# A change to a kernel

A Trainium2 kernel in raw Bass. Each change is traced through the code before it is run; then its result is given, and at the end why.

## The inputs

From the reference program:

~~~python
D_MODEL = 1024
BATCH = 1
SEQ = 512
DEPTH = 1
CHUNK = 64
Q_BLOCK = 64
ROPE_THETA = 500000.0
EPS = 1e-6
A_HEADS = 8
A_HEAD_DIM = 64
A_WIDTH = A_HEADS * A_HEAD_DIM
IDX_HEADS = 16
IDX_DIM = 64
TOPK_MAX = 256
B_HEADS = 4
B_HEAD_DIM = 128
B_WIDTH = B_HEADS * B_HEAD_DIM
CONV_WIDTH = 4
IN_SIZES = (
    A_WIDTH, A_WIDTH, A_WIDTH, A_WIDTH,
    IDX_HEADS * IDX_DIM, IDX_DIM, IDX_HEADS,
    B_WIDTH, B_WIDTH, B_WIDTH, B_WIDTH, B_WIDTH,
    B_HEADS, B_HEADS,
    D_MODEL, D_MODEL,
)
N_IN = sum(IN_SIZES)
kernel_name = 'hybrid_dsa_mlstm_gated_merge'
_drawn_inputs = setup_inputs
def setup_inputs(seed: int = 0) -> dict:
    key = jax.random.key(seed)
    ks = jax.random.split(key, 12)
    f32 = jnp.float32
    x = jax.random.normal(ks[0], (BATCH, SEQ, D_MODEL), f32)
    norm_g = 1.0 + 0.05 * jax.random.normal(ks[1], (DEPTH, D_MODEL), f32)
    w_in = jax.random.normal(ks[2], (DEPTH, D_MODEL, N_IN), f32) * D_MODEL ** -0.5
    conv_w = jax.random.normal(ks[3], (DEPTH, CONV_WIDTH, 2 * B_WIDTH), f32) * CONV_WIDTH ** -0.5
    conv_b = 0.02 * jax.random.normal(ks[4], (DEPTH, 2 * B_WIDTH), f32)
    b_igate = 0.1 * jax.random.normal(ks[5], (DEPTH, B_HEADS), f32)
    b_fgate = 3.0 + 3.0 * jax.random.uniform(ks[6], (DEPTH, B_HEADS), f32)
    head_norm_g = 1.0 + 0.05 * jax.random.normal(ks[7], (DEPTH, B_WIDTH), f32)
    w_branch_a = jax.random.normal(ks[8], (DEPTH, A_WIDTH, D_MODEL), f32) * A_WIDTH ** -0.5
    w_branch_b = jax.random.normal(ks[9], (DEPTH, B_WIDTH, D_MODEL), f32) * B_WIDTH ** -0.5
    w_out = jax.random.normal(ks[10], (DEPTH, D_MODEL, D_MODEL), f32) * D_MODEL ** -0.5
    final_norm_g = 1.0 + 0.05 * jax.random.normal(ks[11], (D_MODEL,), f32)
    return {'x': x, 'norm_g': norm_g, 'w_in': w_in, 'conv_w': conv_w, 'conv_b': conv_b,
            'b_igate': b_igate, 'b_fgate': b_fgate, 'head_norm_g': head_norm_g,
            'w_branch_a': w_branch_a, 'w_branch_b': w_branch_b, 'w_out': w_out,
            'final_norm_g': final_norm_g}
def setup_inputs(seed=0):
    import zlib
    import numpy as np
    out = dict(_drawn_inputs(seed))
    spreads = {}
    factors = {'conv_b': 8.0, 'b_igate': 8.0, 'head_norm_g': 3.752}
    for name, (base, spread) in spreads.items():
        noise = np.random.default_rng([zlib.crc32(name.encode()), seed]).standard_normal(out[name].shape)
        drawn = base * np.exp(spread * noise) if base else spread * noise
        out[name] = __import__('jax').numpy.asarray(drawn.astype(out[name].dtype))
    for name, factor in factors.items():
        out[name] = (out[name] * factor).astype(out[name].dtype)
    return out
~~~

## The kernel

This version passes the check below. Parts that the changes do not touch are left out, as marked.

~~~python
from contextlib import ExitStack
import concourse.bass as bass
from concourse import mybir
ALU = mybir.AluOpType
ACT = mybir.ActivationFunctionType
F32 = mybir.dt.float32
F32R = mybir.dt.float32r
I32 = mybir.dt.int32
P = 128
D_MODEL = 1024
SEQ = 512
CHUNK = 64
EPS = 1e-6
A_HEADS, A_DIM = 8, 64
IDX_HEADS, IDX_DIM = 16, 64
LINE = 256
B_HEADS, B_DIM = 4, 128
CONV_WIDTH = 4
# ... lines 19 to 21 left out
ROWS = 64
HALF = ROT // 2
WIDTH = 512
TILES = SEQ // P
KT = D_MODEL // P
KW = WIDTH // P
# ... lines 28 to 37 left out
GROUPS = ("iq0", "iq1", "aq", "ak", "bq", "bk", "bv", "av", "bo", "bz", "az")
GROUP_COL = {"iq0": COL["iq"], "iq1": COL["iq"] + WIDTH, **{n: COL[n] for n in GROUPS[2:]}}
CHAN_GROUPS = ("bq", "bk")
TURNED = ("aq", "ak")
UNITS = [("small", 0)] + [(g, j) for g in GROUPS for j in ((3, 2, 1) if g in ("iq0", "iq1") else range(TILES))]
UNIT = {u: n for n, u in enumerate(UNITS)}
# ... lines 44 to 62 left out
ATTN = [(i, h) for h in range(A_HEADS) for i in range(TILES)]
PAIR = 2 * TILES
Q_HI, Q_LO = 3, 4
def first_quarter(g):
    return 4 * [u[0] for u in UNITS].index(g)
def score_place(s):
    return first_quarter("iq1") + 4 + (4 * s) // 5
def attn_place(s):
    return first_quarter("bo") + 7 + s
SPLIT_AT = {attn_place(TILES * h - 6) if h > 1 else first_quarter("bo") + 2 * h: h for h in range(A_HEADS)}
def plan():
    at = {}
    def put(p, *job):
        at.setdefault(p, []).append(job)
    first = {g: first_quarter(g) for g in GROUPS}
# ... lines 78 to 92 left out
    for h in range(B_HEADS):
# ... lines 94 to 99 left out
        put(p + 5, "pv_b", h, 1)
    put(first["bv"] + 2, "scales_in")
    put(first["bv"] + 6, "scales")
    for p in range(len(ATTN) + 4):
        q = attn_place(p)
        if p > PAIR and p % PAIR == 2:
            put(q, "pv_a", p // PAIR - 1)
        if 2 <= p < len(ATTN) + 2:
            put(q, "probs_chan", p - 2)
        if p < len(ATTN):
            put(q, "qk_a", p)
# ... lines 111 to 133 stand in the diff
        before[job] = last.get((ring, bank[job]))
        n[ring] += 1
# ... lines 136 to 143 stand in the diff
    start = score_place(IDX_HEADS - 1) + 1
    place = start
    for r in range(ROUNDS):
        at.setdefault(place, []).append((3, r))
        place += 4 if first_quarter("ak") <= place < first_quarter("bq") else 2
# ... lines 149 to 160 left out
def hybrid_kernel(nc, x, norm_g, w_in, conv_w, conv_b, b_igate, b_fgate, head_norm_g,
                  w_branch_a, w_branch_b, w_out, final_norm_g, ident_d, rope_d, out):
    ctx = ExitStack()
    with ctx:
        def sem(name):
            return ctx.enter_context(nc.semaphore(name))
# ... lines 167 to 171 left out
        def at(name, shape, dt, offset):
            return nc.alloc_sbuf_tensor_at(name, shape, dt, offset=offset)
# ... lines 174 to 181 left out
        z_e = zone(8192)
# ... lines 183 to 194 left out
        def const(name, shape, dt=F32):
            size = 4
            for n in shape[1:]:
                size *= n
            t = at(name, shape, dt, o[0])
            o[0] += (size + 31) // 32 * 32
# ... lines 201 to 206 stand in the diff
        conv_b_col = const("conv_b_col", [P, 2 * B_HEADS])
        gate_bias = const("gate_bias", [P, 2 * B_HEADS])
        sumsq = const("sumsq", [P, TILES])
# ... lines 210 to 220 left out
        neg_max = const("neg_max", [P, len(ATTN)])
        p_sum = const("p_sum", [P, len(ATTN)])
        p_rec = const("p_rec", [P, len(ATTN)])
# ... lines 224 to 228 left out
        b_mean_neg = const("b_mean_neg", [P, TILES, B_HEADS])
        out_sq = const("out_sq", [P, TILES, 3])
        out_ms = const("out_ms", [P, TILES])
# ... lines 232 to 237 stand in the diff
        sp = at("sp", [P, 2, SEQ], F32, z_a)
        k_tok = at("k_tok", [P, 2, TILES - 1, P], F32, z_a + 4096)
        state = at("state", [P, 2, TILES - 1, B_DIM + 1], F32, z_a + 7168 + LINE - 32)
# ... lines 241 to 244 left out
        oa_hi = at("oa_hi", [P, KW, SEQ], F32R, z_f)
        oa_lo = at("oa_lo", [P, KW, SEQ], F32R, z_f + 8192)
        gate_ring = [at("gate_ring0", [P, WIDTH], F32, z_a + 16384), at("gate_ring1", [P, WIDTH], F32, z_negm)]
# ... lines 248 to 275 left out
        gated = at("gated", [P, 2, WIDTH], F32, z_e)
# ... lines 277 to 283 left out
        ob_hi = at("ob_hi", [P, KW, SEQ], F32R, z_a)
        ob_lo = at("ob_lo", [P, KW, SEQ], F32R, z_a + 8192)
        v_b = at("v_b", [P, TILES, B_HEADS, B_DIM + 1], F32, z_g1 + LINE - 64)
        o_at = at("o_at", [P, KW, SEQ], F32, z_g1)
# ... lines 288 to 296 left out
        pj = [ctx.enter_context(nc.psum_tensor(f"pj{b}", [P, WIDTH], F32)) for b in range(2)]
        tr = [ctx.enter_context(nc.psum_tensor(f"tr{b}", [P, WIDTH], F32)) for b in range(2)]
        qb = [ctx.enter_context(nc.psum_tensor(f"qb{b}", [P, WIDTH], F32)) for b in range(2)]
        ob = [ctx.enter_context(nc.psum_tensor(f"ob{b}", [P, WIDTH], F32)) for b in range(2)]
# ... lines 301 to 351 left out
        q_lo_made = sem("q_lo_made")
        q_doubled = sem("q_doubled")
# ... lines 354 to 367 left out
        gate_t_made = sem("gate_t_made")
        bo_scaled = sem("bo_scaled")
        b_shift = sem("b_shift")
        zt_made = sem("zt_made")
        z_made = sem("z_made")
        probs_made = sem("probs_made")
# ... lines 374 to 383 stand in the diff
        q_lo_zeroed = sem("q_lo_zeroed")
        eps_made = sem("eps_made")
        sig_made = sem("sig_made")
# ... lines 387 to 441 left out
        def bank_of(job):
            return BANKS[RING_OF[job[0]]][BANK[job]]
        def wait_full(eng, job):
            eng.wait_ge(side_done, ORDER[job] + 1)
        def wait_read(eng, job):
# ... lines 447 to 468 left out
            elif kind == "qk_a":
                eng.wait_ge(z_made, job[1] + 1)
            elif kind == "probs_chan":
# ... lines 472 to 479 stand in the diff
            if u >= len(UNITS) + 2 * KT:
                eng.wait_ge(y_added, u - len(UNITS) - 2 * KT + 1)
            elif u >= len(UNITS):
                eng.wait_ge(sig_made, u - len(UNITS) + 1)
            elif UNITS[u] in STAGED:
                eng.wait_ge(rotated, STAGED.index(UNITS[u]) + 1)
            elif UNITS[u] in TURNS:
                eng.wait_ge(cos_made, TURNS.index(UNITS[u]) + 1)
            elif UNITS[u][0] in CHAN_GROUPS:
# ... lines 489 to 494 stand in the diff
                eng.wait_ge(unit_out, u + 1)
        def wait_slot_used(eng, n):
            if n < N_SMALL_SLOTS:
                eng.wait_ge(unit_full, 1)
            elif n < GATE0:
# ... lines 500 to 502 left out
                else:
                    eng.wait_ge(unit_full, max(u for u, v in enumerate(UNITS) if v[0] == GROUPS[g]) + 1)
            elif n < OUT0:
                c, q = divmod(n - GATE0, 3)
                if q < 2:
                    eng.wait_ge(unit_full, len(UNITS) + 2 * c + q + 1)
                else:
                    eng.wait_ge(branch_full, 2 * c + 2)
        def part(job, e):
            g, j = STAGED[job[1]]
            same, other = slice(e * A_DIM, (e + 1) * A_DIM), slice((1 - e) * A_DIM, (2 - e) * A_DIM)
            src = bank_of(job)[same, :].rearrange("p (b t) -> p b t", t=P)
            b0 = 0 if g == "iq0" else 4
            cols = slice((j - 1) * P, j * P)
            return src, iq_parts[same, e, b0:b0 + 4, cols], iq_parts[other, e, b0:b0 + 4, cols]
        def k_part(b, e):
            same, other = slice(e * A_DIM, (e + 1) * A_DIM), slice((1 - e) * A_DIM, (2 - e) * A_DIM)
            return tr[b % 2][same, :], k_chan[same, b, :], k_parts[same, e, b, :], k_parts[other, e, b, :]
        def turned_rows(g, b):
            return (q_a if g == "aq" else k_chan)[:, b, :]
        def turned_block(s):
            i, h = ATTN[s]
            if h % 2 == 0:
                return probs_t[:, 0:(i + 1) * SEQ].rearrange("p (j n) -> p j n", n=SEQ)[:, :, i * P:(i + 1) * P]
            first = (TILES - i) * SEQ
            return probs_t[:, first:first + (i + 1) * (SEQ + P)].rearrange("p (j n) -> p j n", n=SEQ + P)[:, :, 0:P]
# ... lines 529 to 534 stand in the diff
                return []
            n = group_slot(g) + 4
            if g in ("iq0", "iq1"):
                return {3: [n, n + 1], 2: [n + 2], 1: [n + 3]}[j]
            if g == "az":
                return [n + j] if j < 3 else []
            return [n + j]
        def slots_quarter(u):
            if u == UNIT[("iq0", 3)]:
                return 0
            return 1 if u + 1 < len(UNITS) and UNITS[u + 1][0] != UNITS[u][0] else -1
        @block.sync
        def _(sp):
# ... lines 548 to 551 left out
            for j in range(TILES):
                sp.dma_start(x_tok[:, j, :], x_t[:, j, :]).then_inc(x_in[j], 16)
            def load(n):
# ... lines 555 to 569 left out
                elif n < OUT0:
                    c, q = divmod(n - GATE0, 3)
                    dst = raw.rearrange("p (k n) -> p k n", n=P)
                    if q < 2:
                        col = COL["ga" if q == 0 else "gb"] + c * P
                        sp.dma_start(dst, w_in_k[:, :, col:col + P]).then_inc(raw_in[r], 16)
                    else:
                        sp.dma_start(dst[:, 0:KW, :], wa_k[:, :, c * P:(c + 1) * P]).then_inc(raw_in[r], 16)
                        sp.dma_start(dst[:, KW:2 * KW, :], wb_k[:, :, c * P:(c + 1) * P]).then_inc(raw_in[r], 16)
                else:
                    k = n - OUT0
# ... lines 581 to 587 stand in the diff
                if n == RAW - 1:
                    sp.dma_start(rope[:, :, :, :], rope_d.rearrange("(t p) a d -> p t a d", p=P)).then_inc(late_in, 16)
                    sp.dma_start(gate_bias[:, 0:B_HEADS], b_igate.partition_broadcast(P)).then_inc(late_in, 16)
                    sp.dma_start(gate_bias[:, B_HEADS:2 * B_HEADS], b_fgate.partition_broadcast(P)).then_inc(late_in, 16)
                    sp.dma_start(conv_b_col[:, :], conv_b).then_inc(late_in, 16)
                    sp.dma_start(conv_w_col[:, :, :], conv_w).then_inc(late_in, 16)
                if n == group_slot("ak"):
                    sp.wait_ge(neg_m_made, 1)
                    sp.dma_start(neg_m_d, neg_m[:, :]).then_inc(neg_m_kept, 16)
                if n == group_slot("ak") + 1:
                    sp.wait_ge(neg_m_kept, 16)
                    wait_full(sp, ("gate_cols",))
                    for h in range(B_HEADS):
                        sp.dma_start(neg_m_all[:, h, :], neg_m_d[h].partition_broadcast(P)).then_inc(neg_m_spread, 16)
                if n == group_slot("bo"):
                    wait_full(sp, ("gate_rows",))
                    sp.dma_start(norm_b_row[:, :], head_norm_g.partition_broadcast(P)).then_inc(norm_row_in, 16)
            wait_slot_used(sp, OUT0 - 2)
            sp.dma_start(x_again[:, :, :], x_t).then_inc(x_again_in, 16)
# ... lines 607 to 619 left out
        def _(pool):
# ... lines 621 to 640 left out
            def side(p):
                if p == first_quarter("bo"):
                    wait_full(pool, ("pv_b", B_HEADS - 1, 1))
                    pool.wait_ge(lo_by_pool, sum(1 for m in range(group_slot("bz") + 1) if m not in DVE_SLOTS))
                    for e in range(2):
                        other = slice((1 - e) * A_DIM, (2 - e) * A_DIM)
                        pool.memset(q_lo[other, e::2, :].bitcast(F32), 0.0).then_inc(q_lo_zeroed, 1)
                        pool.wait_ge(q_lo_zeroed, e + 1)
                if p in SPLIT_AT:
                    h = SPLIT_AT[p]
                    same = slice(h % 2 * A_DIM, (h % 2 + 1) * A_DIM)
                    pool.wait_ge(q_hi_made, h + 1)
                    if h % 2:
                        pool.wait_ge(lo_by_pool, lo_count[0])
                        if p // 4 > UNIT[("bz", 0)]:
                            pool.wait_ge(gated_b_made, p // 4 - UNIT[("bz", 0)])
                    hi = q_twice[same, h % Q_HI, :]
                    pool.tensor_tensor(q_lo[same, h % Q_LO, :], q_a[same, h // 2, :], hi.bitcast(F32),
                                       ALU.subtract).then_inc(q_lo_made, 1)
                    pool.wait_ge(q_lo_made, h + 1)
                for job in SIDE.get(p, []):
                    if job[0] == "turn":
                        m = job[1]
                        g, b = TURNS[m]
                        pool.wait_ge(rope_made, 4)
                        pool.wait_ge(swap_in, 64 * (TURNED.index(g) + 1))
                        pool.tensor_tensor(swapped[:, b, :], swapped[:, b, :], sin_t[:, :], ALU.mult).then_inc(sin_made, 1)
                        pool.wait_ge(sin_made, m + 1)
                        pool.wait_ge(cos_made, m + 1)
                        pool.tensor_tensor(turned_rows(g, b), turned_rows(g, b), swapped[:, b, :], ALU.add).then_inc(turned, 1)
                    if job[0] == "decay_b":
                        h = job[1]
                        pool.wait_ge(decay_made, h + 1)
                        d = decay[:, h % 2, :].rearrange("p (c t) -> p c t", t=P)
                        pool.affine_select(out=d, in_=d, compare_op=ALU.is_ge, fill=0.0, base=0,
                                           pattern=[[0, TILES], [1, P]], channel_multiplier=-1).then_inc(decay_cut, 1)
# ... lines 677 to 736 left out
        def _(act):
            steps = [0]
            def link(ins):
                steps[0] += 1
                ins.then_inc(act_step, 1)
                act.wait_ge(act_step, steps[0])
# ... lines 743 to 769 left out
            def job_side(job):
# ... lines 771 to 797 left out
                elif kind == "parts":
# ... lines 799 to 808 left out
                    for e in range(2):
                        _, src, hi, _ = k_part(b, e)
                        act.activation(hi, src, ACT.Copy).then_inc(k_hi_made, 1)
                elif kind == "stage_chan":
                    wait_full(act, job)
                    for e in range(2):
                        src, hi, _ = part(job, e)
                        act.activation(hi, src, ACT.Copy).then_inc(part_hi_made, 1)
                elif kind == "score":
# ... lines 818 to 823 left out
                    act.activation(ob[s % RELUS][:, 0:w], bank_of(job)[:, 0:w], ACT.Relu,
                                   scale=float(IDX_DIM) ** -0.5).then_inc(relu_made, 1)
# ... lines 826 to 845 left out
                elif kind == "kt_b":
# ... lines 847 to 852 left out
                    for c in range(TILES - 1):
                        ins = act.activation(k_tok[:, h % 2, c, :], bank_of(job)[:, c * P:(c + 1) * P], ACT.Copy,
                                             scale=chunk_w[:, c, h:h + 1])
                    ins.then_inc(k_tok_made, 1)
                elif kind == "pv_b":
                    h, g = job[1:]
                    wait_full(act, job)
                    if (h, g) == (0, 0):
                        act.wait_ge(k_lo_made, 2 * KW)
                    act.activation(cell[:, 2 * g:2 * g + 2, h, :],
                                   bank_of(job)[:, 0:2 * (B_DIM + 1)].rearrange("p (c d) -> p c d", d=B_DIM + 1),
                                   ACT.Copy).then_inc(cell_made, 1)
                elif kind == "qk_a":
                    s = job[1]
                    w = (ATTN[s][0] + 1) * P
                    act.wait_ge(z_made, s + 1)
# ... lines 869 to 884 stand in the diff
                done = unit_out
                act.wait_ge(unit_full, u + 1)
                if g == "small":
                    act.activation(small_chan[:, :], src[0:SMALL, :], ACT.Copy).then_inc(done, 1)
                elif g in TURNED:
                    act.activation(raw_chan[TURNED.index(g)][:, j, :], src[:, :], ACT.Copy).then_inc(done, 1)
                elif g in ("iq0", "iq1"):
                    n = STAGED.index((g, j))
# ... lines 893 to 895 left out
                    act.activation(stage[:, n % 2, :], src[:, :], ACT.Copy).then_inc(done, 1)
                elif g in CHAN_GROUPS:
# ... lines 898 to 903 left out
                    act.activation(conv_acc[:, b % 2, :], src[:, :], ACT.Identity,
                                   scale=conv_w_col[:, b, CONV_WIDTH - 1:CONV_WIDTH],
# ... lines 906 to 919 left out
            def split_queries(h):
                e = h % 2
                same, other = slice(e * A_DIM, (e + 1) * A_DIM), slice((1 - e) * A_DIM, (2 - e) * A_DIM)
# ... lines 923 to 958 left out
            for c in range(KT):
                for n in range(GATE0 + 3 * (c + 1), GATE0 + 3 * (c + 2)):
                    round_slot(n)
                for s in range(2):
                    if c == KT - 1:
                        round_slot(OUT0 + 3 + s)
                    u = len(UNITS) + 2 * c + s
                    act.wait_ge(unit_full, u + 1)
                    if c >= 2:
                        act.wait_ge(sig_used, 2 * (c - 2) + s + 1)
                    if c == 0 and s == 0:
# ... lines 970 to 976 stand in the diff
                act.wait_ge(merged, c + 1)
                act.activation(m_hi[:, c, :], prod[:, c % 2, 0, :], ACT.Copy).then_inc(m_hi_made, 1)
            for m, (i, piece, cols) in enumerate(OUT_UNITS):
                width = cols.stop - cols.start
# ... lines 981 to 983 left out
                act.activation(square[:, m % 2, 0:width], y_tok[:, i % 2, cols], ACT.Square,
                               accum_out=out_sq[:, i, piece:piece + 1]).then_inc(y_squared, 1)
                if cols.stop == D_MODEL:
                    act.wait_ge(y_squared, m + 1)
                    act.wait_ge(y_ms, i + 1)
                    act.activation(out_rstd[:, i:i + 1], out_sq[:, i, piece:piece + 1], ACT.Sqrt,
                                   bias=out_ms[:, i:i + 1], scale=1.0 / D_MODEL).then_inc(y_root, 1)
# ... lines 991 to 993 left out
                    act.activation(half, half, ACT.Copy, scale=out_rstd[:, i:i + 1]).then_inc(y_scaled_act, 1)
# ... lines 995 to 998 left out
        def _(dve):
            steps = [0]
            def link(ins):
                steps[0] += 1
                ins.then_inc(dve_step, 1)
                dve.wait_ge(dve_step, steps[0])
# ... lines 1005 to 1018 left out
            def rotate_from_bank(dst, src, cos, sin):
                heads = src.rearrange("p h (a d) -> p h a d", d=HALF)
# ... lines 1021 to 1068 left out
            def score_step(job):
# ... lines 1070 to 1077 left out
                else:
                    dve.wait_ge(relu_used, s)
                    ins = dve.scalar_tensor_tensor(out=acc, in0=ob[s % RELUS][:, 0:w], scalar=wt, in1=acc,
# ... lines 1081 to 1092 left out
            def conv(b):
                u = UNIT[("bq", 0)] + b
                dve.wait_ge(unit_out, u + 1)
                for t in range(CONV_WIDTH - 1):
                    late = CONV_WIDTH - 1 - t
                    acc = conv_acc[:, b % 2, late:SEQ]
                    ins = dve.scalar_tensor_tensor(
# ... lines 1100 to 1104 left out
            def job_side(job):
# ... lines 1106 to 1110 left out
                elif kind == "gate_cols":
                    wait_full(dve, job)
                    src = bank_of(job)[:, 0:TILES * ROWS].rearrange("p (t a h) -> p a t h", a=2, h=32)
# ... lines 1114 to 1118 left out
                elif kind == "parts":
                    b = job[1]
                    for e in range(2):
                        src, _, hi, lo = k_part(b, e)
# ... lines 1123 to 1125 left out
                elif kind == "stage_chan":
                    for e in range(2):
                        src, hi, lo = part(job, e)
# ... lines 1129 to 1151 left out
                elif kind == "state_b":
# ... lines 1153 to 1159 left out
                    for c in range(1, TILES - 1):
                        ins = dve.scalar_tensor_tensor(out=state[:, h % 2, c, :], in0=state[:, h % 2, c - 1, :],
# ... lines 1162 to 1166 left out
                elif kind == "qk_a":
# ... lines 1168 to 1172 left out
                    if s >= 2:
                        wait_full(dve, ("probs_chan", s - 2))
                    dve.tensor_tensor_reduce(out=probs[s % 2][:, 0:w], in0=bank_of(job)[:, 0:w], in1=mask,
                                             scale=-float(A_DIM) ** -0.5, scalar=3.0e38, op0=ALU.add, op1=ALU.min,
                                             accum_out=neg_max[:, s:s + 1]).then_inc(z_made, 1)
                elif kind == "probs_chan":
                    s = job[1]
                    w = (ATTN[s][0] + 1) * P
                    wait_full(dve, job)
                    if s >= PAIR:
# ... lines 1183 to 1211 stand in the diff
                link(absolute(den[:, :, :], cell[:, :, :, B_DIM]))
                link(dve.tensor_tensor(den[:, :, :], den[:, :, :], en_m[:, :, :], ALU.max))
                link(dve.reciprocal(den[:, :, :], den[:, :, :]))
            def unit(u):
                g, j = UNITS[u]
                if g in TURNED:
# ... lines 1218 to 1222 left out
                    dve.tensor_tensor(turned_rows(g, j), pj[u % 2][:, :], cos_t[:, :], ALU.mult).then_inc(cos_made, 1)
                elif g in ("iq0", "iq1"):
# ... lines 1225 to 1227 left out
                    src = pj[u % 2][:, :].rearrange("p (h d) -> p h d", d=A_DIM)
                    cos = rope[:, j, 0, :].unsqueeze(1).to_broadcast([P, A_HEADS, ROT])
                    sin = rope[:, j, 1, :].unsqueeze(1).to_broadcast([P, A_HEADS, ROT])
                    rotate_from_bank(st, src, cos, sin).then_inc(rotated, 1)
                    if n == 0:
                        forget_log()
                elif g in CHAN_GROUPS:
                    conv(j + (0 if g == "bq" else B_HEADS))
                elif g == "bo":
                    if j == 0:
                        cell_scale()
                    dve.wait_ge(gate_t_made, j + 1)
                    c = cell[:, j, :, 0:B_DIM]
                    gate = pj[u % 2][:, :].rearrange("p (h d) -> p h d", d=B_DIM)
                    link(dve.scalar_tensor_tensor(out=gate, in0=gate, scalar=1.0,
# ... lines 1243 to 1258 stand in the diff
                    dve.wait_ge(bo_scaled, j + 1)
                    for h in range(B_HEADS):
                        ins = dve.bn_stats(bn6[:, h, :], cell[:, j, h, 0:B_DIM])
                    link(ins)
                    for h in range(B_HEADS):
# ... lines 1264 to 1279 stand in the diff
                    for job in SIDE.get(p, []):
# ... lines 1281 to 1297 stand in the diff
                for s in range(2):
                    n = 2 * c + s
                    u = len(UNITS) + n
# ... lines 1301 to 1306 left out
                    bank = (qb if s == 0 else ob)[c % 2]
                    dve.tensor_tensor(prod[:, c % 2, s, :], bank[:, :], sig[:, c % 2, s, :], ALU.mult)\
# ... lines 1309 to 1315 left out
            for m, (i, piece, cols) in enumerate(OUT_UNITS):
# ... lines 1317 to 1331 left out
                ins = dve.tensor_tensor(y_norm[:, i % 2, cols], y_tok[:, i % 2, cols], final_row[:, cols], ALU.mult)
# ... lines 1333 to 1341 left out
        def _(pe):
# ... lines 1343 to 1362 left out
            def side(job):
# ... lines 1364 to 1425 left out
                elif kind == "pv_b":
# ... lines 1427 to 1430 left out
                    for c in (2 * g, 2 * g + 1):
                        cols = slice((c % 2) * (B_DIM + 1), (c % 2 + 1) * (B_DIM + 1))
# ... lines 1433 to 1437 left out
                elif kind == "qk_a":
# ... lines 1439 to 1444 left out
                    if i == 0:
                        pe.wait_ge(q_doubled, h + 1)
                        pe.wait_ge(q_lo_made, h + 1)
# ... lines 1448 to 1450 left out
                elif kind == "probs_chan":
                    s = job[1]
                    pe.wait_ge(probs_made, s + 1)
                    i, h = ATTN[s]
                    for j in range(i + 1):
                        n = j if h % 2 == 0 else i - j
                        ins = pe.transpose(bank[:, n * P:(n + 1) * P], probs[s % 2][:, j * P:(j + 1) * P], ident[:, :])
                elif kind == "pv_a":
                    b = job[1]
                    wait_read(pe, ("probs_chan", PAIR * b + PAIR - 1))
                    for j in range(TILES):
                        for e in range(2):
                            same = slice(e * A_DIM, (e + 1) * A_DIM)
                            head = 2 * b + e
# ... lines 1465 to 1472 stand in the diff
                ins.then_inc(side_done, 1)
            for u, (g, j) in enumerate(UNITS):
                bank = pj[u % 2]
                if u >= 2:
                    wait_unit_read(pe, u - 2)
                if g == "small":
                    wait_lo(pe, 0)
                    for k in range(KT):
                        pe.wait_ge(h_lo_made, k + 1)
                        ins = three(bank[0:SMALL, :], w_part(0, k * SMALL, (k + 1) * SMALL), h_part(k, 0, SEQ),
# ... lines 1483 to 1485 left out
                units = [v for v in UNITS if v[0] == g]
                for q in range(4):
                    n = group_slot(g) + q
                    if (g, j) == units[0]:
# ... lines 1490 to 1496 stand in the diff
                        ins = three(bank[:, :], a, b, k == 0, k == KT - 1)
                    if q == 3:
# ... lines 1499 to 1501 left out
                    for job in SIDE.get(4 * u + q, []):
                        side(job)
            for c in range(KT):
                for s in range(2):
                    u = len(UNITS) + 2 * c + s
                    n = GATE0 + 3 * c + s
                    wait_unit_read(pe, u - 2)
                    wait_lo(pe, n)
# ... lines 1510 to 1521 stand in the diff
                    bank = (qb if s == 0 else ob)[c % 2]
                    for k in range(KW):
                        ins = three(bank[:, :], w_part(n, (s * KW + k) * P, (s * KW + k + 1) * P),
                                    (hi[:, k, :], lo[:, k, :]), k == 0, k == KW - 1)
                    ins.then_inc(branch_full, 1)
            def out_part(m, ks):
                i, piece, cols = OUT_UNITS[m]
                if 0 in ks:
                    wait_unit_read(pe, len(UNITS) + 2 * KT + m - 2)
                t = slice(i * P, (i + 1) * P)
                bank = pj[out_bank(m)][:, 0:cols.stop - cols.start]
# ... lines 1533 to 1562 left out
        args.append(nc.dram_tensor(name, a.shape, mybir.dt.from_np(a.dtype), kind="ExternalInput").ap())
# ... lines 1564 to 1578 left out
~~~

## The check

Each version is built for the chip and then run in the instruction-level simulator with its race detector on. The run must end, and the outputs must be finite and agree with the reference within bounds. A version can fail by a data race, a semaphore race, a deadlock, NaN or inf, wrong values, a read of memory that it has not written, or a refusal by the build. The simulator fills memory that was never written with NaN and refuses most reads of bytes that still belong to an earlier tile.

## Change 1, to the kernel above

~~~diff
--- before.py
+++ after.py
@@ -111,23 +111,28 @@
     for j in range(TILES):
         put(first["bz"] + 4 * j + 7, "out_b_chan", j)
         if j < TILES - 1:
-            put(first["az"] + 2 * j + 10, "out_a_chan", j)
+            put(first["az"] + 4 * j + 6, "gate_parts", j)
+    for b in range(KW):
+        p = PAIR * b + PAIR
+        put(attn_place(p + 1), "rec", b)
+        put(attn_place(p + 3), "sums_chan", b)
+        put(attn_place(p + (8 if b < 2 else 6)), "spread", b)
+        if b < KW - 1:
+            put(attn_place(p + 12), "o_scale", b)
     return at, first
 SIDE, FIRST = plan()
 OUT_UNITS = [(i, s, slice(s * WIDTH, (s + 1) * WIDTH)) for i in range(TILES) for s in range(2)][:-1] + \
     [(TILES - 1, 1, slice(WIDTH, WIDTH + WIDTH // 2)), (TILES - 1, 2, slice(WIDTH + WIDTH // 2, 2 * WIDTH))]
 SHARE = 640
-OA_LO_AT = {first_quarter("az") + 2 * j + 12: j for j in range(TILES - 2)}
-LAST_SIDE = ("out_a_chan", TILES - 1)
 RING_OF = {"small_tok": "tr", "ik_chan": "tr", "gate_rows": "tr", "gate_cols": "tr", "stage_chan": "tr",
-           "probs_chan": "tr", "out_a_chan": "tr", "out_b_chan": "tr",
+           "probs_chan": "tr", "sums_chan": "tr", "out_b_chan": "tr",
            "score": "q", "qk_b": "q", "qk_a": "q", "pv_b": "o", "pv_a": "o", "kt_b": "tr", "state_b": "o"}
-NOT_PE = ("scales_in", "scales", "decay_b", "swap", "turn", "parts")
+NOT_PE = ("scales_in", "scales", "decay_b", "swap", "turn", "parts", "rec", "spread", "o_scale", "gate_parts")
 def fills():
     n = {"tr": 0, "q": 0, "o": 0}
     last = {}
     bank, before, order = {}, {}, {}
-    for job in [job for p in sorted(SIDE) for job in SIDE[p] if job[0] not in NOT_PE] + [LAST_SIDE]:
+    for job in [job for p in sorted(SIDE) for job in SIDE[p] if job[0] not in NOT_PE]:
         order[job] = len(order)
         ring = RING_OF[job[0]]
         bank[job] = n[ring] % 2
@@ -136,8 +141,7 @@
         last[(ring, bank[job])] = job
     return bank, before, order
 BANK, BEFORE, ORDER = fills()
-OUT_ORDER = sorted([("out_a_chan", j) for j in range(TILES)] + [("out_b_chan", j) for j in range(TILES)],
-                   key=ORDER.get)
+OUT_ORDER = [("out_b_chan", j) for j in range(TILES)]
 ROUNDS = TOPK // 8
 def round_plan():
     at = {}
@@ -201,6 +205,7 @@
             assert o[0] <= z_const + 3488
             return t
         ident = const("ident", [P, P])
+        rec_rows = at("rec_rows", [PAIR, P], F32, o[0])
         rope = const("rope", [P, TILES, 2, ROT])
         norm_col = const("norm_col", [P, KT])
         conv_w_col = const("conv_w_col", [P, 2 * B_HEADS, CONV_WIDTH])
@@ -232,6 +237,8 @@
         out_rstd = const("out_rstd", [P, TILES])
         neg_m = at("neg_m", [B_HEADS, SEQ], F32, z_negm)
         neg_m_d = nc.dram_tensor("neg_m_d", (B_HEADS, SEQ), F32).ap()
+        rec_d = nc.dram_tensor("rec_d", (A_HEADS, SEQ), F32).ap()
+        rec_all = at("rec_all", [P, 2, SEQ], F32, z_e + 4096)
         neg_m_all = at("neg_m_all", [P, B_HEADS, SEQ], F32, z_h + 4096)
         ik_hi = at("ik_hi", [P, SEQ], F32R, z_a + 10240)
         ik_lo = at("ik_lo", [P, SEQ], F32R, z_a + 12288)
@@ -374,10 +381,15 @@
         probs_t_made = sem("probs_t_made")
         o_at_made = sem("o_at_made")
         oa_gated = sem("oa_gated")
+        oa_hi_made = sem("oa_hi_made")
+        oa_lo_made = sem("oa_lo_made")
+        rec_made = sem("rec_made")
+        rec_rows_made = sem("rec_rows_made")
+        rec_kept = sem("rec_kept")
+        rec_spread = [sem(f"rec_spread{n}") for n in range(2)]
         b_var_made = sem("b_var_made")
         zg_scaled = sem("zg_scaled")
         b_normed = sem("b_normed")
-        gated_a_made = sem("gated_a_made")
         gated_b_made = sem("gated_b_made")
         o_hi = sem("o_hi")
         o_lo = sem("o_lo")
@@ -472,8 +484,8 @@
                 eng.wait_ge(probs_t_made, job[1] + 1)
             elif kind == "pv_a":
                 eng.wait_ge(o_at_made, job[1] + 1)
-            elif kind == "out_a_chan":
-                eng.wait_ge(oa_gated, job[1] + 1)
+            elif kind == "sums_chan":
+                eng.wait_ge(rec_rows_made, job[1] + 1)
             else:
                 eng.wait_ge(o_lo, OUT_ORDER.index(job) + 1)
         def wait_unit_read(eng, u):
@@ -489,6 +501,8 @@
                 eng.wait_ge(conv_done, u - UNIT[("bq", 0)] + 1)
             elif UNITS[u][0] == "bo":
                 eng.wait_ge(bo_scaled, UNITS[u][1] + 1)
+            elif UNITS[u][0] == "az" and UNITS[u][1] < KW - 1:
+                eng.wait_ge(oa_lo_made, UNITS[u][1] + 1)
             elif UNITS[u][0] in ("bz", "az"):
                 eng.wait_ge(zt_made, u - UNIT[("bz", 0)] + 1)
             else:
@@ -529,6 +543,8 @@
         def turned_keys(e, j):
             first = j * (SEQ + P) if e == 0 else (TILES - j) * SEQ
             return probs_t[:, first:first + SEQ - j * P]
+        def gated_bank(b):
+            return pj[UNIT[("az", b)] % 2] if b < KW - 1 else bank_of(("pv_a", b))
         def unit_slots(u):
             g, j = UNITS[u]
             if g == "small":
@@ -581,7 +597,8 @@
                     sp.dma_start(raw, w_out[k * P:(k + 1) * P, :]).then_inc(raw_in[r], 16)
             for n in range(LATE0):
                 if n == OUT0:
-                    wait_full(sp, LAST_SIDE)
+                    wait_full(sp, ("pv_a", KW - 1))
+                    sp.wait_ge(zt_made, 2 * TILES)
                     for late in range(LATE0, N_SLOTS):
                         load(late)
                 load(n)
@@ -869,16 +886,37 @@
                     act.activation(probs[s % 2][:, 0:w], probs[s % 2][:, 0:w], ACT.Exp, scale=-1.0,
                                    bias=neg_max[:, s:s + 1], accum_out=p_sum[:, s:s + 1])\
                         .then_inc(probs_made, 1)
-                elif kind in ("out_a_chan", "out_b_chan"):
+                elif kind == "out_b_chan":
                     j = job[1]
-                    if kind == "out_a_chan":
-                        act.wait_ge(oa_gated, j + 1)
-                        act.activation(oa_hi[:, :, j * P:(j + 1) * P], o_at[:, :, j * P:(j + 1) * P], ACT.Copy).then_inc(o_hi, 1)
+                    wait_full(act, job)
+                    act.activation(ob_hi[:, :, j * P:(j + 1) * P],
+                                   bank_of(job)[:, :].rearrange("p (b t) -> p b t", t=P), ACT.Copy, scale=0.5)\
+                        .then_inc(o_hi, 1)
+                elif kind == "sums_chan":
+                    b = job[1]
+                    wait_full(act, job)
+                    if b:
+                        act.wait_ge(rec_kept, 16 * b)
+                    act.activation(rec_rows[:, :], bank_of(job)[0:PAIR, 0:P], ACT.Copy).then_inc(rec_rows_made, 1)
+                    act.wait_ge(rec_rows_made, b + 1)
+                    act.dma_start(rec_d[2 * b:2 * b + 2, :].rearrange("h (i t) -> (h i) t", t=P), rec_rows[:, :])\
+                        .then_inc(rec_kept, 16)
+                elif kind == "spread":
+                    b = job[1]
+                    act.wait_ge(rec_kept, 16 * (b + 1))
+                    if b < 2:
+                        act.wait_ge(q_lo_made, 2 * b + 6)
+                        act.wait_ge(q_doubled, 2 * b + 6)
                     else:
-                        wait_full(act, job)
-                        act.activation(ob_hi[:, :, j * P:(j + 1) * P],
-                                       bank_of(job)[:, :].rearrange("p (b t) -> p b t", t=P), ACT.Copy, scale=0.5)\
-                            .then_inc(o_hi, 1)
+                        act.wait_ge(o_at_made, b - 1)
+                    for e in range(2):
+                        same = slice(e * A_DIM, (e + 1) * A_DIM)
+                        act.dma_start(rec_all[same, b % 2, :], rec_d[2 * b + e].partition_broadcast(A_DIM))\
+                            .then_inc(rec_spread[b % 2], 16)
+                elif kind == "gate_parts":
+                    b = job[1]
+                    act.wait_ge(oa_gated, b + 1)
+                    act.activation(oa_hi[:, b, :], gated_bank(b)[:, :], ACT.Copy).then_inc(oa_hi_made, 1)
             def evacuate(u):
                 g, j = UNITS[u]
                 src = pj[u % 2]
@@ -970,7 +1008,7 @@
                         act.wait_ge(gated_b_made, TILES)
                     act.activation(sig[:, c % 2, s, :], pj[u % 2][:, :], ACT.Sigmoid).then_inc(sig_made, 1)
                     if c == 0 and s == 0:
-                        job_side(LAST_SIDE)
+                        job_side(("gate_parts", KW - 1))
                 if c == KT - 1:
                     for n in range(OUT0 + 5, N_SLOTS):
                         round_slot(n)
@@ -1183,29 +1221,29 @@
                         wait_full(dve, ("pv_a", s // PAIR - 1))
                     dve.tensor_copy(turned_block(s), bank_of(job)[:, 0:w].rearrange("p (j n) -> p j n", n=P))\
                         .then_inc(probs_t_made, 1)
-                elif kind == "pv_a":
-                    wait_full(dve, job)
-                    dve.tensor_copy(o_at[:, job[1], :], bank_of(job)[:, :]).then_inc(o_at_made, 1)
-                elif kind in ("out_a_chan", "out_b_chan"):
+                elif kind == "rec":
+                    cols = slice(PAIR * job[1], PAIR * (job[1] + 1))
+                    dve.wait_ge(probs_made, cols.stop)
+                    dve.reciprocal(p_rec[:, cols], p_sum[:, cols]).then_inc(rec_made, 1)
+                elif kind == "o_scale":
+                    b = job[1]
+                    wait_full(dve, ("pv_a", b))
+                    dve.wait_ge(rec_spread[b % 2], 32 * (b // 2 + 1))
+                    dve.tensor_tensor(o_at[:, b, :], bank_of(("pv_a", b))[:, :], rec_all[:, b % 2, :], ALU.mult)\
+                        .then_inc(o_at_made, 1)
+                elif kind == "gate_parts":
+                    b = job[1]
+                    dve.wait_ge(oa_hi_made, b + 1)
+                    dve.tensor_tensor(oa_lo[:, b, :], gated_bank(b)[:, :], oa_hi[:, b, :].bitcast(F32), ALU.subtract)\
+                        .then_inc(oa_lo_made, 1)
+                elif kind == "out_b_chan":
                     j = job[1]
                     src = bank_of(job)[:, :].rearrange("p (b t) -> p b t", t=P)
-                    if kind == "out_a_chan":
-                        dve.wait_ge(o_at_made, KW)
-                        wait_full(dve, job)
-                        tile = o_at[:, :, j * P:(j + 1) * P]
-                        dve.scalar_tensor_tensor(out=tile, in0=src, scalar=0.5, in1=tile, op0=ALU.mult, op1=ALU.mult)\
-                            .then_inc(oa_gated, 1)
-                    else:
-                        dve.wait_ge(o_hi, OUT_ORDER.index(job) + 1)
-                        dve.scalar_tensor_tensor(
-                            out=ob_lo[:, :, j * P:(j + 1) * P], in0=src, scalar=0.5,
-                            in1=ob_hi[:, :, j * P:(j + 1) * P].bitcast(F32), op0=ALU.mult, op1=ALU.subtract)\
-                            .then_inc(o_lo, 1)
-            def oa_remainder(j):
-                dve.wait_ge(oa_gated, j + 1)
-                dve.wait_ge(o_hi, TILES + j + 1)
-                dve.tensor_tensor(oa_lo[:, :, j * P:(j + 1) * P], o_at[:, :, j * P:(j + 1) * P],
-                                  oa_hi[:, :, j * P:(j + 1) * P].bitcast(F32), ALU.subtract).then_inc(o_lo, 1)
+                    dve.wait_ge(o_hi, j + 1)
+                    dve.scalar_tensor_tensor(
+                        out=ob_lo[:, :, j * P:(j + 1) * P], in0=src, scalar=0.5,
+                        in1=ob_hi[:, :, j * P:(j + 1) * P].bitcast(F32), op0=ALU.mult, op1=ALU.subtract)\
+                        .then_inc(o_lo, 1)
             def cell_scale():
                 wait_read(dve, ("pv_b", B_HEADS - 1, 1))
                 dve.wait_ge(en_made, 1)
@@ -1243,16 +1281,33 @@
                                                   in1=den[:, j, :].unsqueeze(2).to_broadcast([P, B_HEADS, B_DIM]),
                                                   op0=ALU.add, op1=ALU.mult))
                     dve.tensor_tensor(c, gate, c, ALU.mult).then_inc(bo_scaled, 1)
-                elif g in ("bz", "az"):
-                    n = 4 * ("bo", "bz", "az").index(g) + j
-                    m = n - 4
+                elif g == "bz":
+                    n = TILES + j
                     dve.wait_ge(gate_t_made, n + 1)
-                    if m >= 2:
-                        wait_full(dve, OUT_ORDER[m - 2])
-                    ring = gated[:, m % 2, :]
-                    ins = dve.scalar_tensor_tensor(out=ring, in0=gate_ring[n % 2][:, :], scalar=1.0,
-                                                   in1=pj[u % 2][:, :], op0=ALU.add, op1=ALU.mult)
-                    ins.then_inc(zt_made, 1)
+                    if j >= 2:
+                        wait_full(dve, OUT_ORDER[j - 2])
+                    dve.scalar_tensor_tensor(out=gated[:, j % 2, :], in0=gate_ring[n % 2][:, :], scalar=1.0,
+                                             in1=pj[u % 2][:, :], op0=ALU.add, op1=ALU.mult).then_inc(zt_made, 1)
+                elif g == "az":
+                    n = 2 * TILES + j
+                    last = j == KW - 1
+                    dve.wait_ge(gate_t_made, n + 1)
+                    if last:
+                        wait_full(dve, OUT_ORDER[TILES - 2])
+                    z = gated[:, 0, :] if last else pj[u % 2][:, :]
+                    dve.scalar_tensor_tensor(out=z, in0=gate_ring[n % 2][:, :], scalar=1.0, in1=pj[u % 2][:, :],
+                                             op0=ALU.add, op1=ALU.mult).then_inc(zt_made, 1)
+                    dve.wait_ge(zt_made, TILES + j + 1)
+                    bank = gated_bank(j)[:, :]
+                    if last:
+                        wait_full(dve, ("pv_a", j))
+                        link(dve.scalar_tensor_tensor(out=bank, in0=bank, scalar=0.5, in1=z, op0=ALU.mult, op1=ALU.mult))
+                        dve.wait_ge(rec_spread[j % 2], 32 * (j // 2 + 1))
+                        dve.tensor_tensor(bank, bank, rec_all[:, j % 2, :], ALU.mult).then_inc(oa_gated, 1)
+                    else:
+                        dve.wait_ge(o_at_made, j + 1)
+                        dve.scalar_tensor_tensor(out=bank, in0=bank, scalar=0.5, in1=o_at[:, j, :],
+                                                 op0=ALU.mult, op1=ALU.mult).then_inc(oa_gated, 1)
             def unit_rest(u):
                 g, j = UNITS[u]
                 if g == "bo":
@@ -1264,16 +1319,6 @@
                         ins = dve.bn_aggr(mean_var[:, j, h, :], bn6[:, h, :])
                     ins.then_inc(b_var_made, 1)
                     dve.wait_ge(b_var_made, j + 1)
-                elif g == "az":
-                    ring = gated[:, (TILES + j) % 2, :]
-                    dve.wait_ge(zt_made, TILES + j + 1)
-                    heads = ring.rearrange("p (h d) -> p h d", d=A_DIM)
-                    by_tile = "p (h i) -> p i h"
-                    rec = p_rec[:, :].rearrange(by_tile, i=TILES)[:, j, :]
-                    dve.wait_ge(probs_made, len(ATTN) - TILES + j + 1)
-                    link(dve.reciprocal(rec, p_sum[:, :].rearrange(by_tile, i=TILES)[:, j, :]))
-                    dve.tensor_tensor(heads, heads, rec.unsqueeze(2).to_broadcast([P, A_HEADS, A_DIM]), ALU.mult)\
-                        .then_inc(gated_a_made, 1)
             for u in range(len(UNITS)):
                 for q in range(4):
                     p = 4 * u + q
@@ -1281,17 +1326,13 @@
                         job_side(job)
                     for i, r in TOPK_AT.get(p, []):
                         top_round(i, r)
-                    if p in OA_LO_AT:
-                        oa_remainder(OA_LO_AT[p])
                     if q == 0 and u > 0:
                         unit_rest(u - 1)
                 unit(u)
             unit_rest(len(UNITS) - 1)
             for c in range(KT):
                 if c == 0:
-                    oa_remainder(TILES - 2)
-                    job_side(LAST_SIDE)
-                    oa_remainder(TILES - 1)
+                    job_side(("gate_parts", KW - 1))
                 if c == KT - 1:
                     for n in DVE_SLOTS[2:4]:
                         remainder(dve, n)
@@ -1465,8 +1506,12 @@
                             ins = pe.matmul(bank[same, j * P:SEQ], v_a[:, j, head * A_DIM:(head + 1) * A_DIM],
                                             turned_keys(e, j), start=(j == 0), stop=(j == TILES - 1),
                                             tile_position=(0, e * A_DIM))
-                elif kind in ("out_a_chan", "out_b_chan"):
-                    pe.wait_ge(gated_a_made if kind == "out_a_chan" else gated_b_made, job[1] + 1)
+                elif kind == "sums_chan":
+                    b = job[1]
+                    pe.wait_ge(rec_made, b + 1)
+                    ins = pe.transpose(bank[0:PAIR, 0:P], p_rec[:, PAIR * b:PAIR * (b + 1)], ident[:, :])
+                elif kind == "out_b_chan":
+                    pe.wait_ge(gated_b_made, job[1] + 1)
                     ring = gated[:, OUT_ORDER.index(job) % 2, :]
                     for b in range(KW):
                         ins = pe.transpose(bank[:, b * P:(b + 1) * P], ring[:, b * P:(b + 1) * P], ident[:, :])
@@ -1490,7 +1535,7 @@
                         wait_lo(pe, n)
                     for k in (2 * q, 2 * q + 1):
                         c = (k % 2) * WIDTH
-                        if g in CHAN_GROUPS + TURNED:
+                        if g in CHAN_GROUPS + TURNED + ("az",):
                             a, b = w_part(n, c + j * P, c + (j + 1) * P), h_part(k, 0, SEQ)
                         else:
                             a, b = h_part(k, j * P, (j + 1) * P), w_part(n, c, c + WIDTH)
@@ -1510,12 +1555,11 @@
                     for k in range(KT):
                         ins = three(pj[u % 2][:, :], w_part(n, k * P, (k + 1) * P), h_part(k, 0, SEQ), k == 0, k == KT - 1)
                     ins.then_inc(unit_full, 1)
-                    if c == 0 and s == 0:
-                        side(LAST_SIDE)
                 n = GATE0 + 3 * c + 2
                 wait_lo(pe, n)
                 if c == 0:
-                    pe.wait_ge(o_lo, 2 * TILES)
+                    pe.wait_ge(o_lo, TILES)
+                    pe.wait_ge(oa_lo_made, KW)
                 for s, (hi, lo) in enumerate(((ob_hi, ob_lo), (oa_hi, oa_lo))[::-1]):
                     if c >= 2:
                         pe.wait_ge(sig_used, 2 * (c - 2) + s + 1)
~~~

### Trace

**1. Inventory, in diff order.**
- `plan`: `out_a_chan` goes. `gate_parts` j (0..2) at az+4j+6, `rec`, `sums_chan`, `spread` and `o_scale` arrive.
- Rings: `sums_chan` in "tr". `LAST_SIDE` and `OA_LO_AT` go. `OUT_ORDER` holds four jobs.
- `rec_rows` [8,128] at the offset of `rope`. `rec_d` DRAM [8,512]. `rec_all` [P,2,512] at z_e+4096.
- Semaphores: `oa_hi_made`, `oa_lo_made`, `rec_made`, `rec_rows_made`, `rec_kept`, `rec_spread[2]` in, `gated_a_made` out.
- `wait_read` and `wait_unit_read` get new branches. `gated_bank` names a pj bank or the bank of pv_a 3.
- Sync: the late loads wait on pv_a 3 and `zt_made` 8.
- ACT, DVE and PE: new side jobs. The az unit works channel-major, and its gating runs in PSUM.

**2. Places.** Let F = first quarter of "bo", so bz = F+16, az = F+32, end = F+48, and attn_place(s) = F+7+s.
- `rec` b: s = 9, 17, 25, 33. `sums_chan`: 11, 19, 27, 35. pv_a: 10, 18, 26, 34.
- `spread`: 16, 24, 30, 38 (F+45, still inside). `o_scale`: 20, 28, 36.

Could a wait point forward? `rec` 0 wants `probs_made` 8, from qk_a 7 at s=7. PE's `sums_chan` 0 at 11 wants `rec_made` 1, from 9. `spread` 0 at 16 wants `q_lo_made` 6. `SPLIT_AT` puts head 5 at s=14. `spread` 1 at 24 wants 8, and head 7 is at 22. `spread` 2 at 30 wants `o_at_made` 1, from 20. `spread` 3 at 38 wants 2, from 28. Every wait looks backwards. The maker of `q_doubled` is in left-out lines, but PE needs it for qk_a 20 and 28, so it exists; its exact place is unseen.

**3. Ring "tr".** `fills` takes jobs in the same order as PE issues them, so `BEFORE` covers `sums_chan`. Its reader is ACT, and `wait_read` has `rec_rows_made, job[1] + 1`, raised by the ACT copy. That closes the bank reuse. In "o", pv_a 2 (s=26) reuses pv_a 0's bank after `o_at_made` 1 (s=20), and pv_a 3 (34) after `o_at_made` 2 (28). No cycle.

**4. Reciprocals, value by value.** `ATTN` runs h outer, i inner, so s = 4h+i. `p_rec[:, 8b:8b+8]` transposes to rows (h-2b)*4+i with 128 tokens each. `rec_d[2b:2b+2].rearrange("h (i t) -> (h i) t")` has the same row order. `rec_all[same, b%2]` takes head 2b+e onto partitions 64e..64e+63. pv_a writes `bank[same, j*P:SEQ]` for head 2b+e with tokens in columns. The scaling matches. The transpose output is F32 in PSUM at partition 0, and ACT reads it there, which is legal.

**5. `rec_rows` on top of `rope`.** It needs 512 bytes, and `rope` is 32*ROT bytes, so it stays inside for ROT of 16 or more (ROT itself is left out). Can rope still be read? The printed readers are the iq units, long before bo. The turned queries descend from rope, and ACT's write follows `side_done` of a PE transpose that waited `rec_made`, hence `probs_made` 8, hence qk_a. DVE also issued the iq reads before `rec`. That order covers the printed readers.
- Rewriting: ACT waits `rec_kept` 16b before copy b. The DMA waits `rec_rows_made`. The DRAM read waits `rec_kept` 16(b+1), a full count for all issued so far, with one store in flight at a time.

**6. `rec_all` at z_e+4096.** `zone(8192)` ends exactly at the end of 4096+4096, and `gated` fills the first 4096, so the two are disjoint. What lived there? The waits 6 and 8 on `q_lo_made` fit `q_a` blocks 2 and 3 (heads 4,5 and 6,7), although the declaration is left out. A q_a at z_e of 2048 bytes per block would put block 2 under slot 0 and block 3 under slot 1, and those are the heads waited for. Pool reads `q_a` in the `q_lo` subtract, whose completion gives the count, and `q_hi_made` precedes it.
- `rec_spread[b%2]` gets 32 per b. DVE waits 32*(b//2+1): 32, 32, 64, 64. The second pair starts only after `o_at_made` b-1, whose instruction waited 32 first, so no foreign increments meet the count. Clean.

**7. az in channel order.** PE now does `w_part(n, c + j*P, ...)` against `h_part(k, 0, SEQ)`, so the bank is channels by tokens, the layout of `o_at[:, b, :]`. Each of four units still reads all four slots, so slot release on the group's last `unit_full` still holds. The ACT gate has the same [P,512] shape and the DVE combine waits `gate_t_made`. The factor: 0.5*(1+t)*z*o*rec, as before.
- Operands: first op in0 SBUF, in1 PSUM; second in0 PSUM, in1 SBUF. The last unit uses `gated[:, 0, :]` for z and pv_a 3's bank. There is never a second PSUM input, the case that the Trainium skill's PSUM page says reads zeros.
- Same-engine read-after-write: `dve.wait_ge(zt_made, TILES + j + 1)` (5..8), and `link` between the last two.

**8. `o_at` ready in time?** unit(az,j) follows quarter az+4j+3. `o_scale` 1 is at az+3 and 2 at az+11; unit(az,2) follows az+11, whose side jobs precede it. The last unit needs pv_a 3 (az+9) and spread 3 (az+13), and it follows az+15. All earlier.

**9. pj reuse.** az 0..2 stay in pj until the lo part is done. PE at unit az j+2 waits `oa_lo_made` j+1. `gate_parts` j sits at az+4j+6, in unit j+1, quarter 2, before unit j+2 at az+4j+8. For j=2, az+14 comes before the first gate unit. For az 3, `zt_made` 8 frees pj since z went to SBUF. ACT's read waits `oa_gated`, and DVE's read waits `oa_hi_made`; the bank is never shared in time.
- pv_a 3's bank: PE rewrites ob/qb banks only after `pe.wait_ge(oa_lo_made, KW)`. `gate_parts` 3 runs in the tail: ACT after the first sigmoid, DVE at c == 0, and PE's first gate unit depends on neither. Closed.

**10. `gated` ring.** Slot 0 for az 3 waits `OUT_ORDER[2]`, out_b_chan 2, the last PE reader of slot 0 (bz+15). out_b_chan 3 uses slot 1. `o_hi`/`o_lo` now count four jobs, and PE waits `o_lo` 4. Consistent.

**11. `oa_hi`/`oa_lo` written earlier.** Formerly all of `o_at_made` KW came first; now `gate_parts` 0 at az+6 (s=31) needs only `o_at_made` 1. Does z_f hold live attention data? Its other tenants are left out. Were it `k_parts` [.., e, b, SEQ], then oa_hi[:, b] would cover e=0 of block b and oa_lo[:, b] e=1, used only by heads 2b and 2b+1, finished once pv_a b is done. That fits the new order by block, but the page does not show it.

**12. Late loads.** The wait moves from out_a_chan 3 to pv_a 3 plus `zt_made` 8. That frees the probabilities and both gate rings. If the late slots lay in z_e, the last reads of `gated` and `rec_all` would be open. The slot addresses are left out, so this stays a risk, not a finding.

**13. Weighing.** No printed line yields a fault: counts, banks, layouts and operand rules agree. Among the unseen parts are the tenants of z_f and the late slots' place; either could give a data race. The riskiest new access is the `spread` DMA into `rec_all`, closed by `act.wait_ge(q_lo_made, 2 * b + 6)` with `act.wait_ge(q_doubled, 2 * b + 6)` and, for reuse, `act.wait_ge(o_at_made, b - 1)`. The forecast is that the version will pass, with a data race as the alternative.

Verdict before the run: it passes the check (chance of passing: 77 in 100).

### Result

The version passed the check. It also gave the right result on a Trainium2 chip.

## Why change 1 passed

A near version failed with a semaphore race:

~~~text
SemaphoreRace: Activation (I-1406) increments semaphore 187:rec_spread from 96 to 112 and is not ordered after DVE (I-2545)'s wait for it >= 96, which can be met by Activation (I-1382) (incremented it to 80), Activation (I-1383) (incremented it to 96) and also by Activation (I-1383) (incremented it to 96) and this update: on hardware the wait may pass after either.
~~~

From that version to this one:

~~~diff
--- before.py
+++ after.py
@@ -387,5 +387,5 @@
         rec_rows_made = sem("rec_rows_made")
         rec_kept = sem("rec_kept")
-        rec_spread = sem("rec_spread")
+        rec_spread = [sem(f"rec_spread{n}") for n in range(2)]
         b_var_made = sem("b_var_made")
         zg_scaled = sem("zg_scaled")
@@ -913,5 +913,5 @@
                         same = slice(e * A_DIM, (e + 1) * A_DIM)
                         act.dma_start(rec_all[same, b % 2, :], rec_d[2 * b + e].partition_broadcast(A_DIM))\
-                            .then_inc(rec_spread, 16)
+                            .then_inc(rec_spread[b % 2], 16)
                 elif kind == "gate_parts":
                     b = job[1]
@@ -1229,5 +1229,5 @@
                     b = job[1]
                     wait_full(dve, ("pv_a", b))
-                    dve.wait_ge(rec_spread, 32 * (b + 1))
+                    dve.wait_ge(rec_spread[b % 2], 32 * (b // 2 + 1))
                     dve.tensor_tensor(o_at[:, b, :], bank_of(("pv_a", b))[:, :], rec_all[:, b % 2, :], ALU.mult)\
                         .then_inc(o_at_made, 1)
@@ -1303,5 +1303,5 @@
                         wait_full(dve, ("pv_a", j))
                         link(dve.scalar_tensor_tensor(out=bank, in0=bank, scalar=0.5, in1=z, op0=ALU.mult, op1=ALU.mult))
-                        dve.wait_ge(rec_spread, 32 * KW)
+                        dve.wait_ge(rec_spread[j % 2], 32 * (j // 2 + 1))
                         dve.tensor_tensor(bank, bank, rec_all[:, j % 2, :], ALU.mult).then_inc(oa_gated, 1)
                     else:
~~~

The easiest thing to break is the count that tells DVE a broadcast into `rec_all` has landed. Spread 3 is issued after `act.wait_ge(o_at_made, b - 1)`, which is `o_at_made` 2, set by o_scale 1. Nothing makes it follow o_scale 2's wait, or the increments which that wait counts.

In the near version all spreads raised one `rec_spread`. Spreads 0 to 2 bring it to 96, and spread 3's first DMA raises it from 96 to 112. DVE's wait for >= 96, which is o_scale 2's `32 * (b + 1)` (the others are for 32, 64 and 128), could then be met by that increment too. That is the message's race, between I-1406 and I-2545. Earlier pairs were ordered indirectly: by spread 1 and spread 2 ACT had passed a `z_made` wait raised behind o_scale 0 and o_scale 1 on DVE. After attention step 31 no `z_made` is left.

`rec_spread[b % 2]` sends spread 3 to the other semaphore. Its earlier wait, o_scale 1's for 32, precedes `o_at_made` 2. Spread 2 likewise follows o_scale 0's wait through `o_at_made` 1. The waits are 32, 32, 64, 64, each the whole sum issued.

The checker's rule comes from the message. The Trainium skill's DMA page gives the chip's reason: a later DMA's early engine completions can fill an earlier one's count, so each in-flight slot needs its own semaphore.

The trace in hindsight. Step 6 decided it: the waits are 32, 32, 64, 64, and the second pair starts after `o_at_made` b-1, so no foreign increment meets a count. The near version's message confirms that this was the live risk.

A false statement, in step 11: gate_parts 0 "needs only `o_at_made` 1". unit(az,0) follows the side jobs of az+3, where o_scale 1 stands earlier on DVE's queue and waits for pv_a 1, so pv_a 0 and pv_a 1 are both finished.

Steps 2, 5, 6, 11 and 12 leaned on left-out lines: the maker of `q_doubled`, the size of ROT, where `q_a` lies, the tenants of z_f and the late slots' addresses. The pass shows that the checker found no fault there. The chip gave the right result, but a correct run does not prove an ordering.

To carry over. When DMAs into two alternating slots are counted for a consumer, check for each wait whether the other slot's next DMA may already be in flight, and that each semaphore's next increment is ordered after the previous wait on it or after the increments that wait counted.
